# A change to a kernel

A Trainium2 kernel in raw Bass. Each change is traced through the code before it is run; then its result is given, and at the end why.

## The inputs

From the reference program:

~~~python
D_MODEL = 1024
BATCH = 1
SEQ = 256
DEPTH = 1
CHUNK = 64
Q_BLOCK = 128
EPS = 1e-6
FOX_HEADS = 4
FOX_DIM = 128
GDN_HEADS = 4
GDN_DK = 128
GDN_DV = 128
GDN_CONV = 4
SB_HEADS = 4
SB_DIM = 128
MEM_TOKENS = 256
MEM_HEADS = 4
MEM_DIM = 128
D_FF = 2816
FFN_CONV = 3
N_BRANCH = 3
FOX_W = FOX_HEADS * FOX_DIM
GDN_KW = GDN_HEADS * GDN_DK
GDN_VW = GDN_HEADS * GDN_DV
SB_W = SB_HEADS * SB_DIM
MEM_W = MEM_HEADS * MEM_DIM
IN_SPLITS = (
    FOX_W, FOX_W, FOX_W, FOX_HEADS,
    GDN_KW, GDN_KW, GDN_VW, GDN_HEADS, GDN_HEADS, GDN_VW,
    SB_W, SB_W, SB_W,
    N_BRANCH * D_MODEL,
)
N_IN = sum(IN_SPLITS)
RET_WIDTH = D_MODEL // 2
RET_HEADS = 4
RET_HEAD_DIM = RET_WIDTH // RET_HEADS
CONV_WIDTH = D_MODEL - RET_WIDTH
CONV_GROUPS = 8
CONV_K = 3
MIX_WIDTH = RET_WIDTH + CONV_WIDTH
IN_COLS = 4 * RET_WIDTH + 3 * CONV_WIDTH
CHUNK_2 = 128
ROPE_BASE = 10000.0
N_GROUPS = 8
EXPERTS_PER_GROUP = 8
N_EXPERTS = N_GROUPS * EXPERTS_PER_GROUP
TOP_K = 2
MOE_BLOCK = 128
def setup_inputs(seed=0):
    out = dict(first_inputs(seed))
    for name, value in second_inputs(seed + 1).items():
        if name != "x":
            out[name + "_2"] = value
    return out
def setup_inputs(seed=0):
    import zlib
    import numpy as np
    out = dict(_drawn_inputs(seed))
    spreads = {}
    factors = {'fox_qnorm': 5.192,
     'fox_knorm': 7.632,
     'gdn_onorm': 3.56,
     'gate_bias': 8.0,
     'norm_xq': 8.0,
     'norm_mem': 8.0,
     'mq_norm': 8.0,
     'mk_norm': 8.0,
     'ffn_conv_b': 4.565,
     'ret_gn_w_2': 5.577,
     'norm2_w_2': 3.207,
     'router_g_b_2': 8.0,
     'router_e_b_2': 8.0,
     'final_norm_w_2': 2.845}
    for name, (base, spread) in spreads.items():
        noise = np.random.default_rng([zlib.crc32(name.encode()), seed]).standard_normal(out[name].shape)
        drawn = base * np.exp(spread * noise) if base else spread * noise
        out[name] = __import__('jax').numpy.asarray(drawn.astype(out[name].dtype))
    for name, factor in factors.items():
        out[name] = (out[name] * factor).astype(out[name].dtype)
    return out
~~~

## The kernel

This version passes the check below. Parts that the changes do not touch are left out, as marked.

~~~python
from contextlib import ExitStack
import numpy as np
import concourse.bass as bass
from concourse import mybir
ALU = mybir.AluOpType
ACT = mybir.ActivationFunctionType
F32 = mybir.dt.float32
I32 = mybir.dt.int32
BF16 = mybir.dt.bfloat16
F32R = mybir.dt.float32r
AX = mybir.AxisListType.X
P = 128
# ... lines 13 to 16 left out
H = 4
CHUNK = 64
LEVELS = (1, 2, 4, 8, 16, 32)
# ... lines 20 to 39 left out
C1, NC1 = columns(("ident", P), ("ones", 256), ("inv1024", P), ("eps", 1), ("before", P), ("slots", CAP),
                  ("first", E), ("steps", MAXPASS - 1),
                  ("inv128", P), ("tri", P), ("fox_mask", 384), ("sb_neg", 384), ("sb_mask", 384), ("chunk_mask", P),
                  ("levels", P * len(LEVELS)), ("sel", H * 256), ("negsel", H * P), ("reset", T))
C1_EARLY = C1["inv128"].start
C2, NC2 = columns(("rot", P), ("cosq", T), ("sinq", T), ("cosk", T), ("sink", T), ("decay", H * 384))
SM, NSM = columns(("norm_mix", DC), ("norm_xq", DC), ("norm_mem", DC), ("norm_ffn", DC), ("norm1", DC),
                  ("norm2", DC), ("final", DC), ("fox_q", 1), ("fox_k", 1), ("gdn_o", 1), ("mq", 1), ("mk", 1),
# ... lines 48 to 58 left out
def program(nc, c1_in, c2_in, sm_in, rb_in, x_in, mem_in, dense_in, rows_w_in, router_w_in, experts_in, out):
    with ExitStack() as ctx:
        sems = {}
        def sem(name):
            if name not in sems:
                sems[name] = ctx.enter_context(nc.semaphore(name))
            return sems[name]
# ... lines 66 to 98 left out
        AB, _ = carve("a", LATE, ("t", 2 * H, P), ("u", 2 * H, P), ("fox_q", H, T), ("fox_k", H, T), ("fox_v", TT, 512),
# ... lines 100 to 104 left out
        A["lm"], A["xx"] = (half(sq[:, 4 * i:4 * i + 4, :].rearrange("p a b -> p (a b)"), P) for i in range(2))
# ... lines 106 to 140 left out
        def S_(name, i=0, base=0, rows=P):
            c = SM[name].start + i
            return sm[base:base + rows, c:c + 1]
        ident = C("ident")
        class Banks:
# ... lines 146 to 156 left out
            def full(self, unit):
                n = self.units[unit]
                return sem(f"{self.name}_full{n % len(self.banks)}"), n // len(self.banks) + 1
            def wait(self, eng, unit):
                n = self.units[unit]
                eng.wait_ge(*self.full(unit))
# ... lines 163 to 168 left out
        aux = Banks("aux", (4, 5, 6, 7))
# ... lines 170 to 196 left out
        NORMS = ("mix", "mem", "xq", "ffn", "n1", "n2", "final")
# ... lines 198 to 209 left out
        def _(pe):
# ... lines 211 to 229 left out
            def unit(name, src=HI, ready=None, order=range(DC), by_chunk=False):
                w, seen = parts(name, DC), [0]
                ps = half(proj.fill(pe, name))
                for k, i in [(k, i) for k in order for i in range(2)] if by_chunk else [(k, i) for i in range(2) for k in order]:
                    chunk_ready(ready, k, seen)
                    last = product(ps[:, i, :], chunk_of(w, k, slice(i * P, (i + 1) * P)), chunk_of(src, k, slice(None)),
                                   k == order[0] and not (by_chunk and i), k == order[-1], skip_group_check=by_chunk)
                proj.filled(last, name)
                done[name] = proj.full(name)
            def unit_tok(name, src=HI):
# ... lines 240 to 246 left out
                done[name] = proj.full(name)
            def unit_o(tile, u, src, ready):
# ... lines 249 to 253 left out
                    for k in range(H):
                        chunk_ready((ready, lambda k: k + 1) if u == 0 else None, k, seen)
                        last = product(ps[:, i, :], chunk_of(w, k, slice(n * P, (n + 1) * P)), chunk_of(src, k, slice(None)),
                                       k == 0, k == H - 1)
                proj.filled(last, f"{tile}{u}")
                done[name] = proj.full(f"{tile}{u}")
            def mean_square(name, first=0, last=DC):
                ps = aux.fill(pe, f"ms_{name}") if first == 0 else psum[:, 4 + aux.units[f"ms_{name}"] % 4, :]
                for k in range(first, last):
                    pe.wait_ge(sem("squares"), quarter(name, k // 2))
                    ins = mm(ps[:, 0:T], C("inv1024"), sq[:, k, :], start=(k == 0), stop=(k == DC - 1))
                if last == DC:
                    aux.filled(ins, f"ms_{name}")
            def head_sums(name, ready, src, width, weights="inv128", heads=range(H)):
                for hd in heads:
                    ps = aux.fill(pe, f"{name}{hd}")
                    pe.wait_ge(sem(ready), hd + 1)
                    aux.filled(mm(ps[:, 0:width], C(weights, n=P), src(hd), start=True, stop=True), f"{name}{hd}")
            pe.wait_ge(sem("consts_loaded"), 32)
            mean_square("mix")
            unit("gq0", HI, split_input("mix")); unit("gq1")
            unit("gk0"); unit("gk1")
            unit("gv0"); unit("gv1")
            pe.wait_ge(sem("rows_w_loaded"), 16)
            ps = aux.fill(pe, "rows")
            for k in range(DC):
                last = mm(ps[0:ROWS_W, 0:T], A["rows_w"][:, k, :], A["h"][:, k, :], start=(k == 0), stop=(k == DC - 1))
            aux.filled(last, "rows")
            unit("gz0"); unit("gz1")
            unit("fq0"); unit("fq1")
            head_sums("gss", "gdn_sq", lambda hd: sq[:, 2 * hd:2 * hd + 2, :].rearrange("p a b -> p (a b)"), 512, "ones")
            unit("fk0"); unit("fk1")
            pe.wait_ge(sem("late_consts_loaded"), 16)
            pe.wait_ge(sem("gdn_rows"), 1)
            for unit_name, rows_of in (("tok", ((0, 64), (1, 64))), ("tok_beta", ((2, 32),))):
                ps = aux.fill(pe, unit_name)
                for t in range(TT):
                    for j, (row, base) in enumerate(rows_of):
                        o = (len(rows_of) * t + j) * H
                        last = mm(ps[:, o:o + H], A["rows"][base:base + H, row, t * P:(t + 1) * P],
                                  ident[base:base + H, base:base + H], start=True, stop=True)
                aux.filled(last, unit_name)
            for q in range(2):
                ps = half(aux.fill(pe, f"decay{q}"))
                for i in range(2):
                    hd = 2 * q + i
                    last = mm(ps[:, i, :], C("sel", H, hd * 256, P, 64), A["rows"][64:64 + H, 0, :], start=True, stop=True)
# ... lines 301 to 308 stand in the diff
                    pe.wait_ge(sem(ready), H)
                    ps = aux.fill(pe, f"turn_{nm}{t}")
                    for hd in range(H):
                        last = nc.tensor.transpose(ps[:, hd * P:(hd + 1) * P], src(hd), ident)
                    aux.filled(last, f"turn_{nm}{t}")
            unit("sq1")
            for t in range(TT):
                for q in range(2):
                    ps = half(aux.fill(pe, f"kk{t}{q}"))
                    for i in range(2):
                        hd = 2 * q + i
                        tk = A["gdn_qk"][:, hd, :, t * P:(t + 1) * P]
                        last = mm(ps[:, i, :], tk[:, 1, :], tk, start=True, stop=True)
                    aux.filled(last, f"kk{t}{q}")
            def fox_scores(hd):
                ps = aux.fill(pe, f"fs{hd}")
                if hd == 0:
                    pe.wait_ge(sem("fox_c"), 1)
                pe.wait_ge(sem("fox_qn"), hd + 1)
                pe.wait_ge(sem("fox_kn"), hd + 1)
                cs = A["rows"][0:H, 3, :]
                for t, (lo, n) in enumerate(((0, P), (P, T))):
                    o = ps[:, lo:lo + n]
                    mm(o, A["fox_q"][:, hd, t * P:(t + 1) * P], A["fox_k"][:, hd, 0:n], start=True, stop=False)
                    mm(o, C("negsel", H, hd * P, P), cs[:, 0:n], start=False, stop=False)
                    last = mm(o, cs[:, t * P:(t + 1) * P], C("sel", H, hd * 256, n), start=False, stop=True)
                aux.filled(last, f"fs{hd}")
            def fox_turn(hd):
                ps = aux.fill(pe, f"fpt{hd}")
                pe.wait_ge(sem("fox_p"), hd + 1)
                for j in range(3):
                    last = nc.tensor.transpose(ps[:, j * P:(j + 1) * P],
                                               A["s"][:, hd % 2, (0, 128, 256)[j]:(0, 128, 256)[j] + P], ident)
                aux.filled(last, f"fpt{hd}")
            def pv(name, hd, ready, pt, v):
                ps = aux.fill(pe, f"{name}{hd}")
                pe.wait_ge(sem(ready), hd + 1)
                mm(ps[:, 0:T], v[:, 0, hd * P:(hd + 1) * P], pt[:, hd % 2, 0:T], start=True, stop=False,
                   skip_group_check=True)
                aux.filled(mm(ps[:, P:T], v[:, 1, hd * P:(hd + 1) * P], pt[:, hd % 2, T:384], start=False, stop=True,
                              skip_group_check=True), f"{name}{hd}")
            def sb_scores(hd):
                ps = aux.fill(pe, f"sz{hd}")
                if hd == 0:
                    pe.wait_ge(sem("sb_q"), 2)
                    pe.wait_ge(sem("sb_k"), 2)
                    pe.wait_ge(sem("sb_v"), 2)
# ... lines 356 to 368 left out
            def solve_x(lv, t):
# ... lines 370 to 373 left out
                for hd in range(H):
                    un = t * H + hd
                    last = mm(ps[:, hd * P:(hd + 1) * P], A["lm"][:, un, :], ident if lv == 0 else A["t"][:, un, :],
                              start=True, stop=True)
                aux.filled(last, f"x{lv}{t}")
            def solve_tu(lv, t):
# ... lines 380 to 382 left out
                for nm in ("t", "u"):
                    if nm == "t" and lv == len(LEVELS) - 1:
# ... lines 385 to 393 left out
            def solve_uw(t):
                pe.wait_ge(sem("gdn_u"), 2 * (len(LEVELS) - 1) + t + 1)
# ... lines 396 to 445 left out
            for lv in range(len(LEVELS)):
# ... lines 447 to 529 left out
            def up(c):
# ... lines 531 to 542 left out
                done[name] = proj.full(f"up{c}")
# ... lines 544 to 546 left out
            def down(j):
# ... lines 548 to 560 left out
                done[f"D{j}"] = aux.full("down3") if ends else (sem("ffn_act_used"), 2 * j + 2)
# ... lines 562 to 600 left out
            unit("g20"); unit("g21")
# ... lines 602 to 696 left out
        def _(act):
# ... lines 698 to 722 left out
            def gained_high(name, src, ready, gain, dst):
                for k in range(DC):
                    if k % 2 == 0:
                        act.wait_ge(*ready(k // 2))
                    ac(dst[:, k, :], src[:, k, :], ACT.Copy, scale=S_(gain, k)).then_inc(sem("gained_high"), 1)
# ... lines 728 to 737 left out
            squares("mix", x, lambda q: (sem("x_loaded"), 16))
# ... lines 739 to 742 left out
            high_parts("mix", A["h"], h_high)
            ahead(UNITS[0], 2)
            cv = lambda ch, tap: S_("gdn_conv", 4 * ch + tap)
# ... lines 746 to 757 left out
            ac(rw[0:H, 4, :], ps[0:H, 0:T], ACT.Abs, bias=S_("rows", 0, 0, H))
            ac(rw[64:64 + H, 4, :], ps[64:64 + H, 0:T], ACT.Abs, bias=S_("rows", 2, 64, H))
            link(ac(rw[32:32 + H, 2, :], ps[32:32 + H, 0:T], ACT.Sigmoid))
            ac(rw[0:H, 4, :], rw[0:H, 4, :], ACT.Exp, scale=-1.0)
            ac(A["st"][64:64 + H, 30:31], S_("rows", 1, 64, H), ACT.Exp)
# ... lines 763 to 771 left out
            for hd in range(H):
                act.wait_ge(sem("gdn_silu"), H + hd + 1)
                if hd == 0:
                    act.wait_ge(sem("normed"), chunks("mix"))
# ... lines 776 to 800 left out
            for u in range(2):
                ps = proj.wait(act, f"fk{u}")
                link(ac(A["fox_k"][:, 2 * u:2 * u + 2, :], half(ps), ACT.Copy))
                proj.release(act, f"fk{u}")
                ahead(f"fk{u}")
            act.wait_ge(sem("gdn_k"), H)
            for hd in range(H):
                ac(sq[:, hd, :], A["fox_q"][:, hd, :], ACT.Square).then_inc(sem("fox_sq_q"), 1)
            for hd in range(H):
                ac(sq[:, H + hd, :], A["fox_k"][:, hd, :], ACT.Square).then_inc(sem("fox_sq_k"), 1)
            for j, nm in enumerate("qk"):
                ahead(f"fv{j}")
                for hd in range(H):
                    root(f"fss_{nm}{hd}", sq[:, j * H + hd, :])
            for u in range(2):
                ps = half(proj.wait(act, f"fv{u}"))
                proj.emptied(ac(A["fox_v"][:, :, u * 256:(u + 1) * 256], ps, ACT.Copy), f"fv{u}")
                ahead(f"fv{u}")
            def sb_evac(u):
                nm = ("sq", "sk", "sv")[u // 2]
                ps = half(proj.wait(act, f"{nm}{u % 2}"))
                if nm == "sv":
                    link(ac(A["sb_v"][:, :, (u % 2) * 256:(u % 2 + 1) * 256], ps, ACT.Copy))
                else:
                    c = slice(2 * (u % 2), 2 * (u % 2) + 2)
                    link(ac(A["sb_q" if nm == "sq" else "sb_k"][:, c, :], ps, ACT.Copy, scale=SCALE if nm == "sq" else 1.0))
                proj.release(act, f"{nm}{u % 2}")
                act.sem_inc(sem(f"sb_{nm[1]}"), 1)
                ahead(f"{nm}{u % 2}")
            sb_evac(0)
            act.wait_ge(sem("gdn_beg"), 1)
            for t in range(TT):
                ps = aux.wait(act, f"turn_k{t}")
                for hd in range(H):
                    un = t * H + hd
                    ac(A["k_in"][:, un, :], ps[:, hd * P:(hd + 1) * P], ACT.Copy, scale=A["tok"][:, t, 16 + hd:17 + hd])
                    last = ac(A["k_tail"][:, un, :], ps[:, hd * P:(hd + 1) * P], ACT.Copy,
                              scale=A["tok"][:, t, 4 + hd:5 + hd])
                aux.emptied(last, f"turn_k{t}")
                ps = aux.wait(act, f"turn_v{t}")
                for hd in range(H):
                    un = t * H + hd
                    last = ac(A["v_in"][:, un, :], ps[:, hd * P:(hd + 1) * P], ACT.Copy,
                              scale=A["tok"][:, t, 8 + hd:9 + hd])
                aux.emptied(last, f"turn_v{t}")
            sb_evac(1)
            sb_evac(2)
            def solve_evac(lv, t):
                ps = aux.wait(act, f"x{lv}{t}")
                for hd in range(H):
                    un = t * H + hd
                    last = ac(A["xx"][:, un, :], ps[:, hd * P:(hd + 1) * P], ACT.Copy,
                              scale=A["tok"][:, t, 8 + hd:9 + hd])
                link(last)
                aux.release(act, f"x{lv}{t}")
                act.sem_inc(sem("gdn_xx"), 1)
            def softmax_exp(buf, st, pre, hd, spans):
                act.wait_ge(sem(f"{pre}_max"), hd + 1)
                for t, (lo, n) in enumerate(spans):
                    last = ac(buf[:, hd % 2, lo:lo + n], buf[:, hd % 2, lo:lo + n], ACT.Exp,
                              bias=st[:, 8 * (hd % 2) + 2 + t:8 * (hd % 2) + 3 + t],
                              accum_out=st[:, 8 * (hd % 2) + 4 + t:8 * (hd % 2) + 5 + t])
                last.then_inc(sem(f"{pre}_exp"), 1)
            FSP = ((0, P), (P, T))
            def turned(name, hd, buf, n, done):
                ps = aux.wait(act, f"{name}{hd}")
                link(ac(buf[:, hd % 2, 0:n], ps[:, 0:n], ACT.Copy))
                aux.release(act, f"{name}{hd}")
                act.sem_inc(sem(done), 1)
            steps = iter([*[lambda: None] * LATER, lambda: softmax_exp(A["s"], A["st"], "fox", 0, FSP),
                          lambda: softmax_exp(A["s"], A["st"], "fox", 1, FSP),
                          lambda: turned("fpt", 0, A["pt"], 384, "fox_pT"),
                          lambda: turned("fpt", 1, A["pt"], 384, "fox_pT"),
                          lambda: softmax_exp(A["s"], A["st"], "fox", 2, FSP),
                          lambda: softmax_exp(A["s"], A["st"], "fox", 3, FSP),
                          lambda: turned("fpt", 2, A["pt"], 384, "fox_pT"),
                          lambda: turned("fpt", 3, A["pt"], 384, "fox_pT")])
            def between():
                f = next(steps, None)
                if f:
                    f()
            for lv in range(len(LEVELS)):
                solve_evac(lv, 0)
                solve_evac(lv, 1)
                if lv < 3:
                    sb_evac(3 + lv)
                between()
                between()
            for t in range(TT):
                ps = aux.wait(act, f"sol_w{t}")
                last = ac(A["k_in"][:, t * H:(t + 1) * H, :], half(ps, P), ACT.Copy, scale=-1.0)
                link(last)
                aux.release(act, f"sol_w{t}")
                act.sem_inc(sem("gdn_w"), 1)
            def sb_log(hd):
                ps = aux.wait(act, f"sz{hd}")
                if hd >= 2:
                    act.wait_ge(sem("yc"), hd - 1)
# ... lines 899 to 908 left out
            def gates(b, hf, p):
# ... lines 910 to 915 left out
                for i in range(2):
                    br = "abc".index(b)
                    last = ac(A["gsb"][:, n % 2, i * T:(i + 1) * T], ps[:, i, :], ACT.Sigmoid,
                              bias=S_("gate_b", br * DC + hf * 4 + 2 * p + i))
# ... lines 920 to 1014 left out
            def tap(c):
# ... lines 1016 to 1024 left out
                for g in range(2):
                    ch = g * FC + c
                    last = ac(F["y"][:, c % 3, g, :], ps[:, g, :], ACT.Identity, bias=S_("ffn_b", ch),
                              scale=S_("ffn_conv", 3 * ch + 2))
# ... lines 1029 to 1089 left out
            for u in range(2):
                act.wait_ge(sem("conv_in"), u + 1)
                for i in range(2):
                    ch = 2 * u + i
                    last = ac(R["cat"][:, H + ch, :], R["gc"][:, ch, :], ACT.Copy, scale=S_("conv2", 3 * ch + 2))
# ... lines 1095 to 1147 left out
        def _(dve):
# ... lines 1149 to 1152 left out
                ins.then_inc(sem("dve_chain"), 1)
                dve.wait_ge(sem("dve_chain"), chain[0])
# ... lines 1155 to 1159 left out
            def normalise(name, src, dst, gain, parts=None):
# ... lines 1161 to 1167 left out
                for k in range(DC):
                    last = V.scalar_tensor_tensor(dst[:, k, :], src[:, k, :], S_(gain, k), rs, ALU.mult, ALU.mult)
# ... lines 1170 to 1178 left out
            def gained_low(name, src, gain, parts, k):
                dve.wait_ge(sem("gained_high"), gained(name, k))
                V.scalar_tensor_tensor(parts[1][:, k, :], src[:, k, :], S_(gain, k), parts[0][:, k, :].bitcast(F32),
# ... lines 1182 to 1189 left out
            def lows(name, n=0):
                while w_next[0] <= min(ORDER[name] + n, LAST):
                    w = UNITS[w_next[0]]
                    dve.wait_ge(sem("w_high"), w_next[0] + 1)
                    V.tensor_tensor(low(w), raw[:, place(w), :], high(w).bitcast(F32),
                                    ALU.subtract).then_inc(sem("w_low"), 1)
                    w_next[0] += 1
# ... lines 1197 to 1199 left out
            normalise("mix", x, A["h"], "norm_mix", H_PARTS)
            lows("gk0")
            V.tensor_scalar(A["st"][:, 24:25], S_("fox_q"), SCALE, None, ALU.mult)
# ... lines 1203 to 1205 left out
            for nm, first in (("gq", 0), ("gk", H), ("gv", 2 * H)):
                for u in range(2):
# ... lines 1208 to 1210 left out
                    for s in (1, 2, 3):
                        for i in range(2):
                            ch = first + 2 * u + i
                            o = conv_dst(ch)[:, s:T]
                            ins = V.scalar_tensor_tensor(o, ps[:, i, 0:T - s], S_("gdn_conv", 4 * ch + 3 - s), o,
# ... lines 1216 to 1227 left out
            V.tensor_scalar(rw[0:H, 4, :], ps[0:H, 0:T], S_("rows", 0, 0, H), 0.0, ALU.add, ALU.min)
            link(V.tensor_scalar(rw[64:64 + H, 4, :], ps[64:64 + H, 0:T], S_("rows", 2, 64, H), 0.0, ALU.add, ALU.max))
# ... lines 1230 to 1244 left out
                inverse_root(rs)
                V.scalar_tensor_tensor(A["gdn_qk"][:, hd, 0, :], A["gdn_qk"][:, hd, 0, :], SCALE, rs[:, 0, :],
                                       ALU.mult, ALU.mult)
                V.tensor_tensor(A["gdn_qk"][:, hd, 1, :], A["gdn_qk"][:, hd, 1, :], rs[:, 1, :],
                                ALU.mult).then_inc(sem("gdn_k"), 1)
            ps = aux.wait(dve, "tok")
            aux.emptied(V.tensor_copy(A["tok"][:, :, 0:8], half(ps[:, 0:16], 8)), "tok")
            ps = aux.wait(dve, "tok_beta")
            link(V.tensor_copy(A["tok"][:, :, 8:12], half(ps[:, 0:8], 4)))
            aux.release(dve, "tok_beta")
            dve.sem_inc(sem("gdn_cols"), 1)
            dve.wait_ge(sem("gdn_egc"), 1)
            V.tensor_tensor(A["tok"][:, :, 16:20], A["tok"][:, :, 8:12], A["tok"][:, :, 12:16],
                            ALU.mult).then_inc(sem("gdn_beg"), 1)
            lows("fv1")
            for q in range(2):
                ps = half(aux.wait(dve, f"decay{q}"))
                dve.wait_ge(sem("gdn_eg"), q + 1)
                for i in range(2):
                    hd = 2 * q + i
                    for t in range(TT):
                        un = q * H + 2 * i + t
                        last = V.scalar_tensor_tensor(A["t"][:, un, :], ps[:, i, t * P:(t + 1) * P],
                                                      A["tok"][:, t, hd:hd + 1], C("chunk_mask"), ALU.subtract, ALU.add)
                        last.then_inc(sem("gdn_expo"), 1)
                dve.wait_ge(sem("gdn_expo"), 4 * (q + 1))
                aux.release(dve, f"decay{q}")
            lows("sq1")
            def fox_norm(nm, gain, heads):
                for hd in heads:
                    rs = sq[:, (0 if nm == "q" else H) + hd, :]
                    inverse_root(rs)
                    o = A[f"fox_{nm}"][:, hd, :]
                    V.scalar_tensor_tensor(o, o, gain, rs, ALU.mult, ALU.mult).then_inc(sem(f"fox_{nm}n"), 1)
            def decayed(t):
                for q in range(2):
                    ps = half(aux.wait(dve, f"kk{t}{q}"))
                    if t == 0 and q == 0:
                        dve.wait_ge(sem("gdn_dt"), 2 * H)
                    for i in range(2):
                        hd = 2 * q + i
                        dt = A["t"][:, 2 * hd + t, :].rearrange("p (a b) -> p a b", a=1).broadcast_to([P, 2, P])
                        last = V.tensor_tensor(A["kd"][:, t * H + hd, :, :], half(ps[:, i, :], P), dt, ALU.mult)
                    link(last)
                    aux.release(dve, f"kk{t}{q}")
            def lm(lv):
                m = C("levels", lo=lv * P, n=P).rearrange("p (a b) -> p a b", a=1).broadcast_to([P, 2 * H, P])
# ... lines 1292 to 1302 stand in the diff
                o = A[nm][:, t * H:(t + 1) * H, :]
                src = ident.rearrange("p (a b) -> p a b", a=1).broadcast_to([P, H, P]) if lv == 0 else o
                link(V.tensor_tensor(o, src, ps, ALU.subtract))
                aux.release(dve, f"{nm}{lv}{t}")
                dve.sem_inc(sem(f"gdn_{nm}"), 1)
            def softmax_max(buf, st, pre, unit, hd, spans, mask):
                n = spans[-1][0] + spans[-1][1]
                s = buf[:, hd % 2, 0:n]
                st = st[:, 8 * (hd % 2):8 * (hd % 2) + 8]
                ps = aux.wait(dve, f"{unit}{hd}")
                if hd >= 2:
                    dve.wait_ge(sem(f"{pre}_pT"), hd - 1)
                link(V.tensor_copy(s, ps[:, 0:n]) if mask is None else V.tensor_tensor(s, ps[:, 0:n], mask, ALU.add))
                aux.release(dve, f"{unit}{hd}")
                for t, (lo, w) in enumerate(spans):
                    last = V.reduce_max(st[:, t:t + 1], s[:, lo:lo + w], AX)
                link(last)
                V.tensor_scalar(st[:, 2:4], st[:, 0:2], -1.0, None, ALU.mult).then_inc(sem(f"{pre}_max"), 1)
            def softmax_norm(buf, st, pre, hd, spans):
                st = st[:, 8 * (hd % 2):8 * (hd % 2) + 8]
                dve.wait_ge(sem(f"{pre}_exp"), hd + 1)
                link(V.reciprocal(st[:, 6:8], st[:, 4:6]))
                for t, (lo, w) in enumerate(spans):
                    o = buf[:, hd % 2, lo:lo + w]
                    last = V.tensor_scalar(o, o, st[:, 6 + t:7 + t], None, ALU.mult)
                last.then_inc(sem(f"{pre}_p"), 1)
            def head_out(unit, hd, dst, done):
                ps = aux.wait(dve, f"{unit}{hd}")
                link(split(dst[0][:, hd, :], dst[1][:, hd, :], ps[:, 0:T]))
                aux.release(dve, f"{unit}{hd}")
                dve.sem_inc(sem(done), 1)
            FSP = ((0, P), (P, T))
            fmax = lambda hd: softmax_max(A["s"], A["st"], "fox", "fs", hd, FSP, C("fox_mask"))
            fnorm = lambda hd: softmax_norm(A["s"], A["st"], "fox", hd, FSP)
            fout = lambda hd: head_out("fpv", hd, ya, "ya")
            steps = iter([*[lambda: None] * LATER, lambda: fmax(0), lambda: (fmax(1), fnorm(0)), lambda: fnorm(1), lambda: fout(0),
                          lambda: (fout(1), fmax(2)), lambda: (fmax(3), fnorm(2)), lambda: fnorm(3), lambda: fout(2),
                          lambda: fout(3)])
            def between():
                f = next(steps, None)
                if f:
                    f()
            for lv in range(len(LEVELS)):
                if lv < 5:
                    lows(("sv0", "sv1", "ga00", "ga01", "oa_0")[lv])
                between()
                for t in range(TT):
                    for nm in ("t", "u"):
                        if nm == "u" or lv < len(LEVELS) - 1:
                            solve_sub(lv, t, nm)
                if lv + 1 < len(LEVELS):
                    lm(lv + 1)
                between()
            for t in range(TT):
                ps = aux.wait(dve, f"sol_u{t}")
                link(V.tensor_copy(A["v_in"][:, t * H:(t + 1) * H, :], half(ps, P)))
                aux.release(dve, f"sol_u{t}")
            V.tensor_copy(A["vnew"][0:CHUNK, :].rearrange("p (a b) -> p a b", b=P),
                          A["v_in"][0:CHUNK, 0:H, :]).then_inc(sem("gdn_vnew"), 1)
            dve.wait_ge(sem("gdn_w"), 2)
            def state(n):
                ps = aux.wait(dve, f"dS{n}")
                for hd in range(H):
                    o, d = A["state"][:, hd, :], ps[:, hd * P:(hd + 1) * P]
                    if n == 0:
                        last = V.tensor_copy(o, d)
                    else:
                        last = V.scalar_tensor_tensor(o, o, A["eg"][:, hd, (n + 1) * CHUNK - 1:(n + 1) * CHUNK], d,
                                                      ALU.mult, ALU.add)
                link(last)
                aux.release(dve, f"dS{n}")
                dve.sem_inc(sem("gdn_state"), 1)
            def vnew(n):
                t, po = n // 2, CHUNK * (n % 2)
                ps = aux.wait(dve, f"wS{n}")
                link(V.tensor_tensor(half(A["vnew"][po:po + CHUNK, :], P), A["v_in"][po:po + CHUNK, t * H:(t + 1) * H, :],
                                     half(ps[po:po + CHUNK, :], P), ALU.add))
                aux.release(dve, f"wS{n}")
                dve.sem_inc(sem("gdn_vnew"), 1)
            def sb_keep(hd):
                ps = psum[:, 4 + aux.units[f"sz{hd}"] % 4, 0:384]
                s = A["s"][:, hd % 2, :]
                dve.wait_ge(sem("sb_ln"), hd + 1)
                link(V.scalar_tensor_tensor(s, ps, 0.0, A["pt"][:, hd % 2, :], ALU.max, ALU.add))
                V.tensor_tensor(s, s, C("sb_neg"), ALU.mult).then_inc(sem("sb_lk"), 1)
            def sb_masked(hd):
                dve.wait_ge(sem("sb_sum"), hd + 1)
                ps = psum[:, 4 + aux.units[f"sz{hd}"] % 4, 0:384]
                link(V.tensor_tensor(A["s"][:, hd % 2, :], ps, C("sb_mask"), ALU.add))
                aux.release(dve, f"sz{hd}")
                dve.sem_inc(sem("sb_s"), 1)
            ng = [0]
            def mix(b, hf, p):
                n = ng[0]
                u = 2 * hf + p
                ps = proj.wait(dve, f"o{b}{u}")
                dve.wait_ge(sem("gate"), n + 1)
                g = A["gsb"][:, n % 2, :]
                o = A["mixed"][:, 2 * u:2 * u + 2, :].rearrange("p a b -> p (a b)")
                if b == "a":
                    link(V.tensor_tensor(A["tmp2"][:, u, :], ps, g, ALU.mult))
                elif b == "c":
                    link(V.tensor_tensor(A["tmp"], ps, g, ALU.mult))
                    link(V.tensor_tensor(A["tmp2"][:, u, :], A["tmp2"][:, u, :], A["tmp"], ALU.add))
                else:
                    link(V.tensor_tensor(A["tmp"], ps, g, ALU.mult))
                    link(V.tensor_tensor(o, A["tmp2"][:, u, :], A["tmp"], ALU.add))
                    c = slice(2 * u, 2 * u + 2)
                    split(mixed[0][:, c, :], mixed[1][:, c, :], A["mixed"][:, c, :]).then_inc(sem("mixed"), 1)
                proj.release(dve, f"o{b}{u}")
                dve.sem_inc(sem("gate_used"), 1)
                ng[0] += 1
            sbout = lambda hd: head_out("spv", hd, yc, "yc")
            state(0); lows("ga10"); sb_keep(0); lows("ga11"); sb_keep(1); mix("a", 0, 0); vnew(1); mix("a", 0, 1); sb_masked(0)
            state(1); sb_masked(1); lows("oa_1"); sbout(0); mix("a", 1, 0); lows("gc00"); sbout(1); vnew(2); mix("a", 1, 1)
            lows("gc01")
            sb_keep(2); sb_keep(3); state(2); sb_masked(2); sb_masked(3); vnew(3); lows("oc_0"); sbout(2); sbout(3)
# ... lines 1420 to 1434 stand in the diff
            def residual(names, n=0):
                for nm in names:
                    ps = proj.wait(dve, nm)
                    o = x[:, 2 * n:2 * n + 2, :]
                    link(V.tensor_tensor(o, o, half(ps), ALU.add))
                    proj.release(dve, nm)
                    dve.sem_inc(sem("x_added"), 1)
                    n += 1
            residual(("out00", "out01"))
            lows("out11")
            normalise("mem", M["mem"], M["mem"], "norm_mem", hm)
            lows("mk0")
            residual(("out10", "out11"), 2)
            lows("mq0")
            normalise("xq", x, M["mem"], "norm_xq", H_PARTS)
            lows("mv0")
            V.tensor_scalar(M["st"][:, 24:25], S_("mq"), SCALE, None, ALU.mult)
            def mem_norm(nm, gain, heads):
                for hd in heads:
                    rs = M["sq" if nm == "k" else "sq_q"][:, hd, :]
                    inverse_root(rs)
                    o = M[nm][:, hd, :]
                    V.scalar_tensor_tensor(o, o, gain, rs, ALU.mult, ALU.mult).then_inc(sem("mem_qk"), 1)
            mem_norm("k", S_("mk"), range(H))
            lows("mv1")
            mem_norm("q", M["st"][:, 24:25], (0, 1))
            lows("mo_0")
            def mem_max(hd):
                ps = half(aux.wait(dve, f"mS{hd}"))
                st = M["st"][:, 8 * (hd % 2):8 * (hd % 2) + 8]
                link(V.tensor_reduce(st[:, 0:2], ps, AX, ALU.max))
                V.tensor_scalar(st[:, 2:4], st[:, 0:2], -1.0, None, ALU.mult).then_inc(sem("mem_max"), 1)
            def mem_norm_p(hd):
                st = M["st"][:, 8 * (hd % 2):8 * (hd % 2) + 8]
                dve.wait_ge(sem("mem_exp"), hd + 1)
                link(V.reciprocal(st[:, 6:8], st[:, 4:6]))
                o = half(M["s"][:, hd % 2, :])
                V.tensor_tensor(o, o, st[:, 6:8].rearrange("p (a b) -> p a b", b=1).broadcast_to([P, TT, T]),
                                ALU.mult).then_inc(sem("mem_p"), 1)
            mout = lambda hd: head_out("mpv", hd, ym, "ym")
            mem_max(0)
            mem_norm("q", M["st"][:, 24:25], (2,))
            mem_max(1); mem_norm_p(0); mem_norm_p(1)
            mem_norm("q", M["st"][:, 24:25], (3,))
            mem_max(2); mout(0); mem_norm_p(2); mem_max(3); mout(1); lows("mo_1"); mem_norm_p(3); mout(2); mout(3)
            lows("U0")
# ... lines 1481 to 1494 left out
            def taps(c):
                ps = half(proj.wait(dve, f"up{c}")) if c >= 2 else F["up"][:, c, :, :]
                dve.wait_ge(sem("ffn_tap"), c + 1)
                for s in (1, 2):
                    for g in range(2):
                        ch = g * FC + c
                        o = F["y"][:, c % 3, g, s:T]
                        last = V.scalar_tensor_tensor(o, ps[:, g, 0:T - s], S_("ffn_conv", 3 * ch + 2 - s), o,
# ... lines 1503 to 1545 left out
                    raw, o = R[f"{nm}raw"][:, 2 * q:2 * q + 2, :], R[nm][:, 2 * q:2 * q + 2, :]
                    V.tensor_tensor(o, ps, sin, ALU.mult)
                    link(V.tensor_tensor(raw, raw, cos, ALU.mult))
                    link(V.tensor_tensor(o, o, raw, ALU.add))
                    aux.release(dve, f"rot_{nm}{q}")
                    dve.sem_inc(sem(f"ret_{nm}"), 1)
            rotary("q")
            lows("gc20")
            rotary("k")
            lows("gc21")
            def ret_decay(hd):
                ps = aux.wait(dve, f"rs{hd}")
                if hd >= 2:
                    dve.wait_ge(sem("ret_o"), hd - 1)
                d0 = C2["decay"].start + hd * 384
                link(V.tensor_tensor(R["pt"][:, hd % 2, :], ps[:, 0:384], R["c2"][:, d0:d0 + 384], ALU.mult))
                aux.release(dve, f"rs{hd}")
                dve.sem_inc(sem("ret_p"), 1)
            for hd in range(H):
                ret_decay(hd)
                if hd % 2:
                    lows(f"u2{hd // 2}")
            lows("gb20")
            def conv_in(u):
                ps = half(proj.wait(dve, f"u2{u}"))
                dve.wait_ge(sem("conv_gc"), u + 1)
                o = R["gc"][:, 2 * u:2 * u + 2, :]
                link(V.tensor_tensor(o, o, ps, ALU.mult))
                proj.release(dve, f"u2{u}")
                dve.sem_inc(sem("conv_in"), 1)
            conv_in(0)
            for hd in range(H):
                ps = aux.wait(dve, f"rm{hd}")
                o = R["qraw"][:, hd, :]
                link(V.tensor_tensor(o, o, ps[:, 0:T], ALU.subtract))
                aux.release(dve, f"rm{hd}")
                dve.sem_inc(sem("ret_d"), 1)
            lows("gb21")
            conv_in(1)
            lows("g20")
            for u in range(2):
                dve.wait_ge(sem("conv_tap"), u + 1)
                for s in (1, 2):
                    for i in range(2):
                        ch = 2 * u + i
                        o = R["cat"][:, H + ch, s:T]
                        last = V.scalar_tensor_tensor(o, R["gc"][:, ch, 0:T - s], S_("conv2", 3 * ch + 2 - s), o,
# ... lines 1593 to 1603 stand in the diff
                o = R["cat"][:, c, :]
                link(V.tensor_tensor(o, o, R["gb"][:, 2 * u:2 * u + 2, :], ALU.mult))
                split(cat[0][:, c, :], cat[1][:, c, :], o).then_inc(sem("cat"), 2)
            lows("o200")
            for hd in range(H):
                dve.wait_ge(sem("ret_g"), hd // 2 + 1)
                link(V.tensor_tensor(R["cat"][:, hd, :], R["qraw"][:, hd, :], R["g"][:, hd, :], ALU.mult))
                split(cat[0][:, hd, :], cat[1][:, hd, :], R["cat"][:, hd, :]).then_inc(sem("cat"), 1)
            lows("o201")
            lows("o210")
            residual(("o200",))
            lows("o211")
            residual(("o201", "o210", "o211"), 1)
            normalise("n2", x, h, "norm2")
            link(V.memset(X["zero"], 0.0))
            dve.sem_inc(sem("zeroed"), 1)
            lg, r = X["lg"], X["r"]
            for t in range(TT):
                ps = aux.wait(dve, f"router{t}")
                link(V.tensor_copy(lg[:, t, :], ps[:, 0:72]))
                aux.release(dve, f"router{t}")
            link(V.tensor_reduce(r[:, :, 0:1], lg[:, :, 0:8], AX, ALU.max))
            link(V.tensor_scalar(r[:, :, 1:2], r[:, :, 0:1], -1.0, None, ALU.mult))
            dve.sem_inc(sem("group_max"), 1)
            def first_of_max(dst, src, top):
                for t in range(TT):
                    last = V.scalar_tensor_tensor(r[:, t, 16:24], src[:, t, :], r[:, t, top:top + 1], C("first", n=8),
                                                  ALU.is_ge, ALU.mult)
                link(last)
                link(V.tensor_reduce(r[:, :, 24:25], r[:, :, 16:24], AX, ALU.max))
                for t in range(TT):
                    last = V.tensor_scalar(dst[:, t, :], r[:, t, 16:24], r[:, t, 24:25], None, ALU.is_equal)
                link(last)
            first_of_max(X["one_g"], lg[:, :, 0:8], 0)
            for t in range(TT):
                oh = X["one_g"][:, t, :].rearrange("p (a b) -> p a b", b=1).broadcast_to([P, 8, 8])
                last = V.tensor_tensor(half(X["el"][:, t, :], 8), half(lg[:, t, 8:72], 8), oh, ALU.mult)
            link(last)
            for t in range(TT):
                last = V.tensor_reduce(r[:, t, 32:40], X["el"][:, t, :].rearrange("p (g e) -> p e g", e=8), AX, ALU.add)
            link(last)
            link(V.tensor_reduce(r[:, :, 3:4], r[:, :, 32:40], AX, ALU.max))
            first_of_max(r[:, :, 40:48], r[:, :, 32:40], 3)
            for t in range(TT):
                last = V.scalar_tensor_tensor(r[:, t, 32:40], r[:, t, 40:48], NEG, r[:, t, 32:40], ALU.mult, ALU.add)
            link(last)
# ... lines 1650 to 1725 left out
            for k in range(DC):
                V.scalar_tensor_tensor(h[:, k, :], half(psum[:, k // 2, :])[:, k % 2, :], S_("final", k), sq[:, 0, :], ALU.mult,
# ... lines 1728 to 1790 left out
def constants():
# ... lines 1792 to 1804 left out
    full = np.ones((P, P), bool)
    ok = np.concatenate([strict, full, strict], 1)
# ... lines 1807 to 1810 left out
    lv = []
    for s in LEVELS:
        lv.append((i[:, None] // (2 * s) == i[None, :] // (2 * s)) & (i[:, None] // s % 2 == 0) & (i[None, :] // s % 2 == 1))
    put(c1, C1, "levels", np.concatenate(lv, 1))
    for hd in range(H):
# ... lines 1816 to 1835 left out
    for hd in range(H):
# ... lines 1837 to 1843 left out
def kernel(**inputs):
# ... lines 1845 to 1856 left out
    for name, key in (("norm_mix", "norm_mix"), ("norm_xq", "norm_xq"), ("norm_mem", "norm_mem"), ("norm_ffn", "norm_ffn"),
                      ("norm1", "norm1_w_2"), ("norm2", "norm2_w_2"), ("final", "final_norm_w_2"), ("fox_q", "fox_qnorm"),
                      ("fox_k", "fox_knorm"), ("gdn_o", "gdn_onorm"), ("mq", "mq_norm"), ("mk", "mk_norm"),
# ... lines 1860 to 1928 left out
~~~

## The check

Each version is built for the chip and then run in the instruction-level simulator with its race detector on. The run must end, and the outputs must be finite and agree with the reference within bounds. A version can fail by a data race, a semaphore race, a deadlock, NaN or inf, wrong values, a read of memory that it has not written, or a refusal by the build. The simulator fills memory that was never written with NaN and refuses most reads of bytes that still belong to an earlier tile.

## Change 1, to the kernel above

~~~diff
--- before.py
+++ after.py
@@ -301,8 +301,8 @@
                 aux.filled(last, f"decay{q}")
             unit_tok("fv0"); unit_tok("fv1")
             head_sums("fss_q", "fox_sq_q", lambda hd: sq[:, hd, :], T)
+            unit("sq0")
             head_sums("fss_k", "fox_sq_k", lambda hd: sq[:, H + hd, :], T)
-            unit("sq0")
             for t in range(TT):
                 for nm, src, ready in (("k", lambda hd: A["gdn_qk"][:, hd, 1, t * P:(t + 1) * P], "gdn_k"),
                                        ("v", lambda hd: A["gdn_v"][:, hd, t * P:(t + 1) * P], "gdn_v")):
@@ -1292,11 +1292,12 @@
                 V.tensor_tensor(A["lm"], A["kd"][:, :, 1, :], m, ALU.mult).then_inc(sem("gdn_lm"), 1)
             fox_norm("q", A["st"][:, 24:25], range(H))
             lows("sk0")
-            fox_norm("k", S_("fox_k"), range(H))
+            fox_norm("k", S_("fox_k"), (0, 1))
             decayed(0)
             decayed(1)
             lm(0)
             lows("sk1")
+            fox_norm("k", S_("fox_k"), (2, 3))
             V.tensor_tensor(A["gdn_qk"][:, :, 0, :], A["gdn_qk"][:, :, 0, :], A["eg"], ALU.mult)
             def solve_sub(lv, t, nm):
                 ps = half(aux.wait(dve, f"{nm}{lv}{t}"), P)
@@ -1420,15 +1421,15 @@
             lows("gc10")
             mix("c", 0, 0); lows("gc11"); mix("c", 0, 1)
             for hd in range(H):
-                if hd >= 2:
-                    lows(("oc_1", "gb00")[hd - 2])
+                if hd:
+                    lows(("oc_1", "gb00", "gb01")[hd - 1])
                 rs = sq[:, hd, :]
                 inverse_root(rs)
                 o = A["gdn_v"][:, hd, :]
                 link(V.scalar_tensor_tensor(o, o, S_("gdn_o"), rs, ALU.mult, ALU.mult))
                 link(V.tensor_tensor(o, o, A["gz"][:, hd, :], ALU.mult))
                 split(yb[0][:, hd, :], yb[1][:, hd, :], o).then_inc(sem("yb"), 1)
-            mix("c", 1, 0); lows("gb01"); mix("c", 1, 1)
+            mix("c", 1, 0); mix("c", 1, 1)
             lows("gb10")
             mix("b", 0, 0); lows("gb11"); mix("b", 0, 1); lows("ob_1")
             lows("out00"); mix("b", 1, 0); mix("b", 1, 1); lows("out10")
@@ -1593,11 +1594,12 @@
                                                       ALU.mult, ALU.add)
                     link(last)
             for hd in range(H):
+                if hd == 2:
+                    lows("g21")
                 rs = sq[:, hd, :]
                 inverse_root(rs)
                 o = R["qraw"][:, hd, :]
                 link(V.scalar_tensor_tensor(o, o, S_("ret_gn", hd), rs, ALU.mult, ALU.mult))
-            lows("g21")
             for u in range(2):
                 dve.wait_ge(sem("conv_gb"), u + 1)
                 c = slice(H + 2 * u, H + 2 * u + 2)
~~~

### Trace

1. Hunks in order.
 - PE: `unit("sq0")` (a proj bank, weight halves of sq0) now precedes the four `fss_k` head sums (aux banks 4 to 7, `sq[:, 4..7, :]`).
 - DVE: `fox_norm("k", ..., range(H))` is split. Heads 0 and 1 stay; heads 2 and 3 go after `lm(0)` and `lows("sk1")`. Touched: `sq[:, 6, :]`, `sq[:, 7, :]`, `A["fox_k"]`, `fox_kn`.
 - DVE: `oc_1`, `gb00`, `gb01` lows now run at hd 1, 2, 3; `gb01` leaves its place between the two `mix("c", 1, ...)`.
 - DVE: `lows("g21")` moves to before hd 2 in the ret norm loop.

2. Hunk 1: can PE stall at sq0 while ACT waits for `fss_k`? ACT evacuates fk0 and fk1, then runs `ahead("fv0")`, the `fss_q` roots, `ahead("fv1")`, the `fss_k` roots. Aux order and proj order are each unchanged, so bank numbers and `full` counts stay. If proj owns banks 0 to 3, the ones aux leaves, sq0 takes the bank of fk0, released before any root. The Banks lines for proj are left out.

3. Weights for sq0: DVE reaches `lows("sq1")` after the decay loop, whose visible waits on other engines are on PE work issued before fv0 and on `gdn_egc` and `gdn_eg`. The ACT lines for these are left out. The body of `ahead` is left out, but its reach can be bounded. DVE runs `lows("oa_0")` at level 4, ACT's last visible `ahead` is that of sv1 at level 2, and `solve_evac(5, 0)` needs DVE's level 4 subtraction. So `ahead` must reach at least three units, over ga00 and ga01 to oa_0. Then `ahead("fk1")` already issues sq0's high part. No cycle appears.

4. Hunk 2: who else owns `sq[:, 6..7, :]` at the new place? The alias line reads `A["lm"], A["xx"] = (half(sq[:, 4 * i:4 * i + 4, :]...), P) for i in range(2))`. A chunk is 256 columns and a unit 128. Hence `lm` units 0..7 are chunks 0..3, and `xx` units 0..7 are chunks 4..7; `xx` units 4..7 are chunks 6 and 7.

5. In `fox_norm("k")`, `rs = sq[:, H + hd, :]`: hd 2 gives chunk 6, hd 3 gives chunk 7. `inverse_root(rs)` works on that chunk, and `V.scalar_tensor_tensor(o, o, gain, rs, ...)` reads it. The last such read is now after `lm(0)`.

6. The other writer is ACT in `solve_evac(0, t)`: `ac(A["xx"][:, un, :], ps[...], ACT.Copy, ...)`. For t = 0, un = 0..3, chunks 4 and 5: heads 0 and 1 precede `lm(0)`, so those stay covered. For t = 1, un = 4..7, chunks 6 and 7, exactly the moved heads.

7. What orders `solve_evac(0, 1)` after the moved norm? ACT waits for `x01`. PE's `solve_x(0, 1)` multiplies `A["lm"]` by `ident`. The producer signal is `then_inc(sem("gdn_lm"), 1)` on `lm(0)`, the only DVE result x0 needs. Before, all four k norms sat ahead of that instruction; now two sit behind it. Lines 370 to 373 are left out, but their natural waits are the bank fill and `gdn_lm`.

8. Could another wait close it? The kk banks are released inside `decayed`, before `lm(0)`. `lows("sk1")` raises `w_low` before the moved norm, so a PE wait for sk1 orders nothing after it. `fox_kn` is the moved norm's own signal; its visible waiter is `fox_scores(hd)`, needing `hd + 1`. Counts 3 and 4 belong to heads 2 and 3, which DVE handles as `fmax(2)` and `fmax(3)` well into the solve steps, not before x0. In the printed lines, ACT's `sb_evac(2)` waits for another engine only at sk0. Nothing printed links count 4 of `fox_kn` to x0.

9. The overlap is therefore open: DVE reads and rewrites chunks 6 and 7 while ACT may store `xx` units 4..7. The Trainium skill's overview page says engines run independently and meet only through semaphores, so text order across the two supplies nothing. If ACT lands first, `fox_k` is scaled by solver data; if DVE writes after it, `xx` is corrupted.

10. Hunk 3: the order of lows stays oc_1, gb00, gb01, gb10. Each waits only for `w_high`; the ACT lines that issue gb01 high are partly left out, so a stall there stays undecided. `inverse_root` and `yb` counts are unchanged.

11. Hunk 4: `lows("g21")` again follows `lows("g20")`; its operands are weight halves, not `qraw` or `sq`. No new overlap is visible.

12. Weighing: the certain missing edge is step 7's, on every schedule, met early in the solve. An unseen stall in hunk 3 ranks below it. The forecast is a data race in `sq` chunks 6 and 7 between DVE's late k norm and ACT's `xx` stores.

Verdict before the run: it fails with a data race (chance of passing: 8 in 100).

### Result

The version failed with a data race.

~~~text
RaceCondition: Single-core race (core 0)
WRITE(all_sq_64) without proper synchronization with prior op READ(all_sq_64) which is DVE instruction #122, but this WRITE is only synchronized with DVE instructions through #119.
Prior Instruction I-8164 : DVE TensorScalarPtr wait:S[dve_chain]>=33 out=[dt.float32@a_fox_k_70_set+512:[[1024, 128], [1, 256]]] in=[dt.float32@a_fox_k_70_set+512:[[1024, 128], [1, 256]], dt.float32@all_sm_59_set+57:[[328, 128], [1, 1]], dt.float32@all_sq_64_set+1536:[[2048, 128], [1, 256]]] op0=AluOpType.mult reverse0=False op1=AluOpType.mult reverse1=False apply_transpose=False is_tensor_scalar_addr=False is_scalar_tensor_tensor=True is_tensor_tensor_scan=False negate_second_output=False  update:S[fox_kn]++1
Current Instruction I-6806 : ACT Activation wait:S[aux_full3]>=7 out=[dt.float32@all_sq_64_set+1536:[[2048, 128], [1, 128]]] in=[dt.float32@psum_set+3584:[[4096, 128], [1, 128]], 0, dt.float32@a_tok_82_set+32:[[48, 128], [1, 1]], 0] func=ActivationFunctionType.Copy 
~~~

## Trying a fix

Step 9 found this race. The message's offset 1536 is chunk 6 of `sq`: DVE #122 reads it for head 2 in `fox_k`, and ACT's `xx` unit 4 overwrites it. Order through #119, likely `lm(0)`, falls short; moving heads 2 and 3 before `lm(0)` covers both chunks.

~~~diff
--- before.py
+++ after.py
@@ -1296,7 +1296,7 @@
             decayed(0)
             decayed(1)
+            fox_norm("k", S_("fox_k"), (2, 3))
             lm(0)
             lows("sk1")
-            fox_norm("k", S_("fox_k"), (2, 3))
             V.tensor_tensor(A["gdn_qk"][:, :, 0, :], A["gdn_qk"][:, :, 0, :], A["eg"], ALU.mult)
             def solve_sub(lv, t, nm):
~~~

Both late norms now precede the `gdn_lm` increment that leads through `solve_x` to ACT's `xx` stores, while still following `decayed(1)`. No count or wait is added, and their roots depend on no `lm(0)` result. The remaining risk is a stall hidden by the early race: `lows("gb01")` now precedes both `mix("c", 1, ...)` calls, and the lines that issue its high part are left out. Passing looks more likely than not. Chance of passing: 77 in 100.

The patched version passed the check.

The pass bears out that an order of the late norms before `gdn_lm` is enough, which rested on left-out lines of `solve_x`; the patched version was not run on a chip. The patch cures the fault. It gives up running heads 2 and 3 behind `lm(0)` and `lows("sk1")`. A wait for count 4 of `fox_kn` in `solve_evac`, before its first store, would keep that. No hunk was tested alone.

## Why change 1 failed

Two names for the same bytes carry no order between engines: the last use under the old name has to come before a signal that the writer under the new name waits for, directly or through a third engine. The rule comes from the aliasing line and the Trainium skill's overview, by which engines run in parallel and only semaphores order them. Before the change, all four k norms preceded `lm(0)`, so its one `gdn_lm` increment protected them. A chip lacks the same edge, so wrong `fox_k` or `xx` values are possible there (not run).

The trace in hindsight. Steps 4 to 8 decided it, and they hold. Head 3 with chunk 7 is the same pattern, though the message does not name it; the patch moves both heads.

Step 7 rested on left-out lines of `solve_x`, and step 8 on those of `ahead`, which `sb_evac` calls; the failing run and the pass both agree with them. Steps 2, 3 and 10 left proj banks, `ahead` and the high parts partly unseen. Step 3 also puts the wait for `gdn_egc` in the decay loop; it stands before that loop, which does not change the result. The first run stopped at ACT's copy out of `x01`, which PE fills after sq0 and the `fss_k` sums, so it had already passed hunk 1 without a stall; the lows of step 10 come later, and it did not reach them. The patched version keeps hunks 1, 3 and 4 of the change and passed, so the stall that step 10 left undecided did not occur in that run.

To carry over. When work is moved past an instruction that signals another engine, list the aliases of each buffer that the work reads or writes. Check that some signal after the moved work, directly or through a third engine, still holds back every later conflicting access that another engine makes through an alias.
